# A change to a kernel

A Trainium2 kernel in raw Bass. Each change is traced through the code before it is run; then its result is given, and at the end why.

## The inputs

From the reference program:

~~~python
D_MODEL = 1024
BATCH = 1
SEQ = 1024
DEPTH = 2
N_MIXERS = 2
N_SB = (DEPTH + 1) // 2
N_MLA = DEPTH // 2
HEAD_DIM = 64
N_SB_HEADS = 12
N_MLA_HEADS = 12
MLA_Q_RANK = 768
MLA_KV_RANK = 256
MLA_NOPE = 64
MLA_ROPE = 32
MLA_QK = MLA_NOPE + MLA_ROPE
MLA_V = 64
N_MEM = 256
N_MEM_HEADS = 4
MEM_HEAD_DIM = 64
MEM_Q = N_MEM_HEADS * MEM_HEAD_DIM
MIX_WIDTH = N_SB_HEADS * HEAD_DIM + MEM_Q
SB_IN = 3 * N_SB_HEADS * HEAD_DIM + MEM_Q
MLA_IN = MLA_Q_RANK + MLA_KV_RANK + MLA_ROPE + MEM_Q
D_FF = -(-8 * D_MODEL // (3 * 256)) * 256
Q_BLOCK = 128
ROPE_THETA = 10000.0
EPS = 1e-6
kernel_name = "hybrid_stickbreak_mla_memory_swiglu"
_drawn_inputs = setup_inputs
def setup_inputs(seed: int = 0) -> dict:
    key = jax.random.key(seed)
    ks = iter(jax.random.split(key, 32))
    def w(shape, fan_in, extra=1.0):
        return jax.random.normal(next(ks), shape, jnp.float32) * (fan_in ** -0.5) * extra
    def gain(shape):
        return 1.0 + 0.05 * jax.random.normal(next(ks), shape, jnp.float32)
    res_scale = (2.0 * DEPTH) ** -0.5
    x = jax.random.normal(next(ks), (BATCH, SEQ, D_MODEL), jnp.float32)
    mem = jax.random.normal(next(ks), (BATCH, N_MEM, D_MODEL), jnp.float32)
    offset = jax.random.randint(next(ks), (BATCH, 1), 0, 1024, dtype=jnp.int32)
    positions = offset + jnp.arange(SEQ, dtype=jnp.int32)[None, :]
    return {
        "x": x,
        "mem": mem,
        "positions": positions,
        "ln_attn": gain((DEPTH, D_MODEL)),
        "w_out": w((DEPTH, MIX_WIDTH, D_MODEL), MIX_WIDTH, res_scale),
        "ln_mem": gain((DEPTH, D_MODEL)),
        "w_mem_kv": w((DEPTH, D_MODEL, 2 * MEM_Q), D_MODEL),
        "g_qn_mem": gain((DEPTH, MEM_HEAD_DIM)),
        "g_kn_mem": gain((DEPTH, MEM_HEAD_DIM)),
        "ln_ffn": gain((DEPTH, D_MODEL)),
        "w_ffn_gu": w((DEPTH, D_MODEL, 2 * D_FF), D_MODEL),
        "w_ffn_down": w((DEPTH, D_FF, D_MODEL), D_FF, res_scale),
        "sb_w_in": w((N_SB, D_MODEL, SB_IN), D_MODEL),
        "mla_w_in": w((N_MLA, D_MODEL, MLA_IN), D_MODEL),
        "mla_q_norm": gain((N_MLA, MLA_Q_RANK)),
        "mla_w_q_up": w((N_MLA, MLA_Q_RANK, N_MLA_HEADS * MLA_QK), MLA_Q_RANK),
        "mla_kv_norm": gain((N_MLA, MLA_KV_RANK)),
        "mla_w_kv_up": w((N_MLA, MLA_KV_RANK, N_MLA_HEADS * (MLA_NOPE + MLA_V)), MLA_KV_RANK),
        "mla_g_qn": gain((N_MLA, MLA_QK)),
        "mla_g_kn": gain((N_MLA, MLA_QK)),
    }
def setup_inputs(seed=0):
    import zlib
    import numpy as np
    out = dict(_drawn_inputs(seed))
    spreads = {}
    factors = {'ln_attn': 3.249,
     'ln_mem': 8.0,
     'g_qn_mem': 8.0,
     'g_kn_mem': 8.0,
     'mla_q_norm': 8.0,
     'mla_kv_norm': 8.0,
     'mla_g_qn': 8.0,
     'mla_g_kn': 8.0}
    for name, (base, spread) in spreads.items():
        noise = np.random.default_rng([zlib.crc32(name.encode()), seed]).standard_normal(out[name].shape)
        drawn = base * np.exp(spread * noise) if base else spread * noise
        out[name] = __import__('jax').numpy.asarray(drawn.astype(out[name].dtype))
    for name, factor in factors.items():
        out[name] = (out[name] * factor).astype(out[name].dtype)
    return out
~~~

## The kernel

This version passes the check below. Parts that the changes do not touch are left out, as marked.

~~~python
from contextlib import ExitStack
import concourse.bass as bass
import numpy as np
from concourse import mybir
P = 128
F32 = mybir.dt.float32
F32R = mybir.dt.float32r
I32 = mybir.dt.int32
ALU = mybir.AluOpType
ACT = mybir.ActivationFunctionType
AX = mybir.AxisListType.X
D = 1024
S = 1024
ND, NS = D // P, S // P
HALF = 512
DEPTH = 2
HD = 64
HEADS = 12
PAIRS = HEADS // 2
NOPE, ROPE = 64, 32
QK = NOPE + ROPE
Q_RANK, KV_RANK = 768, 256
MEM, MEM_HEADS = 256, 4
MEM_Q = MEM_HEADS * HD
FF = 2816
# ... lines 26 to 32 left out
CONST_AT = HT_AT + 2 * ND * S * 4
WORK_AT = CONST_AT + 5 * 1024
X_AT = 229344 - NS * D * 4
OPENING_AT = WORK_AT + 116 * 1024 + 128
OPENING_END = OPENING_AT + 10752
class Memory:
    def __init__(self, nc, at, end):
        self.nc, self.at, self.end = nc, at, end
    def __call__(self, name, shape, dtype=F32):
        size = int(np.prod(shape[1:])) * 4
        t = self.nc.alloc_sbuf_tensor_at(name, shape, dtype, offset=self.at)
        self.at += (size + 31) // 32 * 32
# ... lines 45 to 53 stand in the diff
    def __exit__(self, *exc):
        super().__exit__(*exc)
        if exc[0] is None:
            self.nc.clear_and_free_semaphores(self.semaphores)
            self.nc.all_engine_barrier()
# ... lines 59 to 64 left out
class Constants:
    def __init__(self, k, sem):
        self.k, self.t = k, [k["ident"], k["tmp_strict"], k["tmp_causal"], k["tmp_upper"], k["tmp_lower"]]
        self.filled, self.made, self.copied = sem("const_filled"), sem("const_made"), sem("const_copied")
# ... lines 69 to 76 left out
    def on_vector(self, dve):
# ... lines 78 to 81 left out
            if name == "strict":
                dve.tensor_copy(self.k[name][:, P:2 * P], self.t[n][:])
# ... lines 84 to 90 stand in the diff
    NH = ND // 2
    NU = NF
# ... lines 93 to 98 left out
    small = Memory(nc, WORK_AT + 104 * KB, WORK_AT + 104 * KB + 512)
# ... lines 100 to 155 left out
    QUARTERS = ((0, 0), (0, 1), (1, 0), (1, 1))
    LAST = NU - 1
# ... lines 158 to 164 stand in the diff
        (g_in, w_hi_done, w_lo_done, o_hi_done, o_lo_done, w_used, made, mixed, squared, root, inverse, normed, turned,
         b_raw_done, t1_made, t2_made, t3_made, t4_made, x_out) = (
# ... lines 167 to 173 left out
                             "hid_done"))
        left_out = {n: sem(f"left_out_{n}") for n in LEFT}
# ... lines 176 to 184 stand in the diff
        block = ctx.enter_context(nc.Block())
        def pairs(eng, step):
# ... lines 187 to 203 left out
        def wait_used(eng, g):
            p, i = divmod(g, NC)
            if i == NC - 1:
                eng.wait_ge(dn_made, 4 * (p + 1))
            else:
                eng.wait_ge(dn_used, (NC - 1) * p + i + 1)
        @block.sync
        def _(sp):
            def load_gu(i, b):
                sp.dma_start(raw[b][:], gu_rows[:, :, bass.ds(i * 2 * P + b * FF, 2 * P)]).then_inc(gu_in[b], 16)
            def keep(name, i):
                src = mixed_hid[name][:] if name in mixed_hid else hidden({"a11": 0, "a12": 2, "a22": 3, "s3": 1}[name])
                sp.dma_start(a_dram[bass.ds(i * P + LEFT.index(name) * NC * P, P), :], src).then_inc(left_out[name], 16)
# ... lines 217 to 219 left out
            def keep_sheared(i, n):
                sp.wait_ge(sheared, 4 * i + n + 1)
# ... lines 222 to 234 left out
            def load_left(g):
                p, i = divmod(g, NC)
                name = DOWN[p][0]
                if g >= RING:
                    sp.wait_ge(a_lo_done, g - RING + 1)
# ... lines 240 to 246 left out
            def load_down(g):
                p, i = divmod(g, NC)
                load_left(g)
                if p < 3:
                    if g >= RING:
                        sp.wait_ge(wd_hi_done, g - RING + 1)
# ... lines 253 to 258 left out
            def store(r, c, p, n):
                rows, cols = quarter(r, c)
# ... lines 261 to 273 stand in the diff
            sp.dma_start(w_raw[0][:, HALF:D], w_out[0:P, HALF:D]).then_inc(w_in[2], 16)
            for c in range(1, ND):
                if c >= 2:
                    sp.wait_ge(w_lo_done, w_split(c - 2))
                sp.dma_start(w_raw[c % 2][:], w_out[c * P:(c + 1) * P, :]).then_inc(w_in[c % 2], 16)
# ... lines 279 to 281 left out
            for t in range(NS):
                sp.dma_start(x[:, t, :], x_dram[t * P:(t + 1) * P, :]).then_inc(x_in[t], 16)
            with nc.allow_non_contiguous_dma("gain"):
                sp.dma_start(gcol[:], gain_columns(gain)).then_inc(g_in, 16)
            def keep_x(t):
                sp.wait_ge(mixed, 2 * (t + 1))
                sp.dma_start(x_att[t * P:(t + 1) * P, :], x[:, t, :]).then_inc(x_out, 16)
# ... lines 289 to 294 left out
            sp.wait_ge(made, 2 * NS)
# ... lines 296 to 306 left out
            for g in range(RING, NDOWN):
# ... lines 308 to 314 left out
                for m in range(4):
                    for (r, c), at in (((0, 0), 5 + 2 * m), ((0, 1), 23 + m), ((1, 1), 27 + m), ((1, 0), 33 + m)):
                        if g == at:
                            t, cols = 4 * r + m, quarter(r, c)[1]
                            sp.dma_start(x[:, t, cols], x_att[t * P:(t + 1) * P, cols]).then_inc(x_back[r, c], 16)
# ... lines 320 to 323 left out
                if early and g == 5 * NC + 6:
                    sp.wait_ge(summed["t4"], NC)
                    early.load(nc, sp)
                if early and g == 6 * NC + 1:
                    early.load_weights(nc, sp, 3)
                    early.load_gains(nc, sp)
            store(1, 1, 5, 2)
# ... lines 331 to 337 stand in the diff
                u = 2 * i + b
                a11, a12 = stationary(0, b), stationary(1, b)
# ... lines 340 to 354 left out
            def shear(i, n, first):
# ... lines 356 to 362 left out
                if n >= 2:
                    pool.wait_ge(sheared, 4 * i + (1, 3)[n - 2])
                if name in mixed_hid:
                    pool.wait_ge(left_out[name], 16 * i + 16)
                pool.tensor_tensor(out, left, right, op).then_inc(sheared, 1)
# ... lines 368 to 384 left out
            def lower_right(g):
                p, i = divmod(g, NC)
                pool.wait_ge(wd_hi_done, g + 1)
                pool.tensor_tensor(wd_lo[g % RING][:], held[HELD_AT[DOWN[p][1]]][i][:], as_f32(wd_hi[g % RING][:]),
                                   ALU.subtract).then_inc(wd_lo_done, 1)
# ... lines 390 to 406 left out
        def _(act):
# ... lines 408 to 480 left out
            for h, arrived in ((0, w_in[0]), (1, w_in[2])):
                cols = slice(h * HALF, (h + 1) * HALF)
# ... lines 483 to 778 left out
        def _(pe):
# ... lines 780 to 834 left out
            def mix_part(n, c, first, last):
                t, half = n // 2, n % 2
                cols, rows = slice(half * HALF, (half + 1) * HALF), slice(t % 4 * P, (t % 4 + 1) * P)
# ... lines 838 to 893 left out
            for g in range(NDOWN):
                down(g)
# ... lines 896 to 902 stand in the diff
        low_mem = low_mem or mem
        self.lag, self.np, self.query_scale = lag, lag + 1, query_scale
# ... lines 905 to 908 left out
        self.o_tmp = mem(f"{tag}_o_tmp", [HD, HALF])
        self.o_out = [mem(f"{tag}_o_out{s}", [HD, HALF]) for s in range(2)]
# ... lines 911 to 913 left out
        (self.scores_made, self.raw_max, self.nmax_done, self.exp_done, self.inv_done, self.rows_done,
         self.turned, self.hi_done, self.split_done, self.pv_made, self.tmp_done, self.out_done) = (
# ... lines 916 to 922 stand in the diff
        if plan is None:
            plan = [6] + [min(self.ns, 4 * n + 6 + 4 * (j + 1) // blocks_of(half)) for n, (h, half) in enumerate(jobs)
# ... lines 925 to 952 left out
        self.opening, steps = steps, []
# ... lines 954 to 1046 left out
    def dve(self, dve, steps, turn=0, extra=None, ready=None):
        for kind, *step in steps:
# ... lines 1049 to 1082 left out
            elif kind == "E":
                n = step[0]
                dve.wait_ge(self.tmp_done, turn * self.nj + n + 1)
                dve.wait_ge(self.stored[n % 2], 16 + 16 * (turn * (self.nj // 2) + n // 2))
# ... lines 1087 to 1090 left out
    def begin(self, sp):
        for s in (self.pv_made, self.out_done):
            sp.sem_inc(s, 1)
        for s in self.stored:
            sp.sem_inc(s, 16)
    def sync(self, sp, turn=0):
# ... lines 1097 to 1105 stand in the diff
    return ap.unsqueeze(1).broadcast_to([P, n, w])
class MemoryTiles:
    PIECES = 4
    def __init__(self, nc, tag, raws):
        KB = 1024
        def place(name, at, shape, dtype=F32, base=WORK_AT):
            return Memory(nc, base + int(at * KB), 229344)(f"{tag}_{name}", shape, dtype)
        self.xn, self.junk = place("xn", 0, [P, 4, D]), place("junk", 16, [P, D])
        self.early_junk = place("early_junk", 100, [P, D])
        self.mem_x = place("mem_x", 22, [P, MEM // P, D], F32, HT_AT)
        self.raw = [place(f"raw{n}", at, [P, 2, 2 * MEM_Q], F32, base) for n, (base, at) in enumerate(raws)]
        self.wkv_hi = [place(f"wkv_hi{n}", at, [P, 2, 2 * MEM_Q], F32R) for n, at in enumerate((52, 56, 60, 72))]
        self.wkv_lo = [place(f"wkv_lo{n}", at, [P, 2, 2 * MEM_Q], F32R) for n, at in enumerate((76, 80, 84, 88))]
        self.wq_raw = place("wq_raw", 44, [P, ND, MEM_Q])
        self.wq_hi, self.wq_lo = place("wq_hi", 64, [P, ND, MEM_Q], F32R), place("wq_lo", 92, [P, ND, MEM_Q], F32R)
        small = Memory(nc, WORK_AT + 104 * KB, X_AT)
        self.ss, self.std, self.rstd = (small(f"{tag}_{n}", [P, NS]) for n in ("ss", "std", "rstd"))
        self.mss, self.mstd, self.mrstd = (small(f"{tag}_{n}", [P, MEM // P]) for n in ("mss", "mstd", "mrstd"))
        self.gcol, self.mcol = small(f"{tag}_gcol", [P, ND]), small(f"{tag}_mcol", [P, ND])
        self.small = small
class EarlyMemory:
    def __init__(self, tiles, mem_dram, w_kv, ln, ln_mem):
        self.m, self.mem_dram, self.ln, self.ln_mem = tiles, mem_dram, ln, ln_mem
        self.rows = w_kv.rearrange("(c p) n -> p c n", p=P)
    def enter(self, sem):
        self.m_in, self.w_in = [sem(f"em_in{t}") for t in range(2)], [sem(f"ew_in{n}") for n in range(4)]
# ... lines 1132 to 1135 left out
    def load_weights(self, nc, sp, n):
        if n >= 3:
            sp.wait_ge(self.w_lo_done, n - 2)
        sp.dma_start(self.m.raw[n][:], self.rows[:, 2 * n:2 * n + 2, :]).then_inc(self.w_in[n], 16)
    def load(self, nc, sp):
        for t in range(2):
            sp.dma_start(self.m.mem_x[:, t, :], self.mem_dram[t * P:(t + 1) * P, :]).then_inc(self.m_in[t], 16)
        for n in range(3):
            self.load_weights(nc, sp, n)
    def load_gains(self, nc, sp):
        with nc.allow_non_contiguous_dma("gains"):
            sp.dma_start(self.m.mcol[:], gain_columns(self.ln_mem)).then_inc(self.g_in, 16)
            sp.dma_start(self.m.gcol[:], gain_columns(self.ln)).then_inc(self.g_in, 16)
# ... lines 1149 to 1165 left out
    def upper_weights(self, act, n):
        act.wait_ge(self.w_in[n], 16)
# ... lines 1168 to 1184 left out
        dve.wait_ge(self.root, 1)
        dve.reciprocal(self.m.rstd[:, 0:4], self.m.std[:, 0:4]).then_inc(self.inverse, 1)
# ... lines 1187 to 1193 stand in the diff
    NM = MEM // P
    NKH, NB, RING = NM * MEM_HEADS, MEM_Q // P, 3
# ... lines 1196 to 1199 left out
    k_hh = place("k_hh", 28, [P, MEM_HEADS, MEM], F32R)
    k_ll = place("k_ll", 32, [P, MEM_HEADS, MEM], F32R)
    v = place("v", 36, [P, NM, MEM_HEADS, 2 * HD], F32R)
# ... lines 1203 to 1205 left out
    rq = place("rq", 75.5, [P, NS * MEM_HEADS])
    small = m.small
    hss, hstd, hrstd = (small(f"{tag}_{n}", [P, NKH]) for n in ("hss", "hstd", "hrstd"))
    q_std, few, heads = small(f"{tag}_q_std", [P, NS * MEM_HEADS]), small(f"{tag}_few", [P, 1]), small(f"{tag}_heads", [P, 2])
# ... lines 1210 to 1214 left out
    with Phase(nc) as ctx:
        sem = lambda n: ctx.semaphore(f"{tag}_{n}")
        x_in = [sem(f"x_in{t}") for t in range(NS)] if x_dram is not None else None
        m_in, w_in, wq_in = [sem(f"m_in{t}") for t in range(NM)], [sem(f"w_in{n}") for n in range(4)], sem("wq_in")
# ... lines 1219 to 1228 left out
        constants = None if early else Constants(k, sem)
# ... lines 1230 to 1232 left out
        turns = [(a, t) for a in range(2) for t in range(NM)]
# ... lines 1234 to 1241 left out
        def _(sp):
            if not early:
                for t in range(NM):
                    sp.dma_start(mem_x[:, t, :], mem_dram[t * P:(t + 1) * P, :]).then_inc(m_in[t], 16)
                for t in range(4):
                    sp.dma_start(x[:, t, :], x_dram[t * P:(t + 1) * P, :]).then_inc(x_in[t], 16)
                for n in range(4):
                    sp.dma_start(m.raw[n][:], kv_rows[:, 2 * n:2 * n + 2, :]).then_inc(w_in[n], 16)
                with nc.allow_non_contiguous_dma("gains"):
                    sp.dma_start(m.mcol[:], gain_columns(ln_mem)).then_inc(col_in, 16)
                    sp.dma_start(m.gcol[:], gain_columns(ln)).then_inc(col_in, 16)
                for t in range(4, NS):
                    sp.dma_start(x[:, t, :], x_dram[t * P:(t + 1) * P, :]).then_inc(x_in[t], 16)
            sp.dma_start(m.wq_raw[:], q_rows).then_inc(wq_in, 16)
            sp.dma_start(gk[:], g_k.partition_broadcast(P)).then_inc(g_in, 16)
# ... lines 1257 to 1262 stand in the diff
                constants.on_pool(pool)
                for n in range(4):
# ... lines 1265 to 1424 left out
        def _(pe):
# ... lines 1426 to 1438 left out
            def project(u, c):
# ... lines 1440 to 1445 left out
                cols = slice(b * P, (b + 1) * P)
# ... lines 1447 to 1504 left out
    mem = Memory(nc, WORK_AT + 40 * KB, WORK_AT + 71 * KB)
    with Phase(nc) as ctx:
        jobs = [(h, half) for h in range(MEM_HEADS) for half in range(2)]
# ... lines 1508 to 1520 stand in the diff
        rq_of = lambda n: rq[:].rearrange("p (t h) -> p t h", h=MEM_HEADS)[:, 4 * jobs[n][1]:4 * jobs[n][1] + 4, jobs[n][0]]
        four_of = lambda ap: ap.rearrange("p (i m) -> p i m", m=MEM)
        block = ctx.enter_context(nc.Block())
        @block.sync
        def _(sp):
            ahead.load(sp)
            for n, (h, half) in enumerate(jobs):
# ... lines 1528 to 1535 stand in the diff
                for i in ahead.at.get(n, ()):
                    ahead.lower(pool, i)
# ... lines 1538 to 1646 left out
class Ahead:
    def __init__(self, raw, hi, lo, sources, at):
        self.raw, self.hi, self.lo, self.sources, self.at = raw, hi, lo, sources, at
        self.count = len(sources)
# ... lines 1651 to 1665 left out
class StickTiles:
    def __init__(self, nc, tag):
        def place(name, at, shape, dtype=F32):
            return Memory(nc, WORK_AT + int(at * 1024), 229344)(f"{tag}_{name}", shape, dtype)
        self.stage = [place(f"{n}32", 4 * i, [P, S]) for i, n in enumerate("qkv")]
        self.q_st, self.k_hh = place("q_st", 12, [P, 2, S], F32R), place("k_hh", 20, [P, 2, S], F32R)
        self.k_ll, self.v = place("k_ll", 128, [P, 2, S], F32R), place("v", 71, [P, NS, 2, HD])
        self.raw = [place(f"raw{i}", 92 + 4 * i, [P, ND, P]) for i in range(3)]
        self.w_hi = [place(f"w_hi{i}", 104 + 4 * i, [P, ND, P], F32R) for i in range(3)]
        self.w_lo = [place(f"w_lo{i}", 116 + 4 * i, [P, ND, P], F32R) for i in range(3)]
    def stage_out(self, dve, what, half, bank):
        dst, cols = self.stage["qkv".index(what)], slice(half * HALF, (half + 1) * HALF)
# ... lines 1678 to 1680 left out
    def upper_half(self, dve, half, part):
        cols = slice(half * HALF, (half + 1) * HALF)
# ... lines 1683 to 1691 left out
    def upper_keys(self, act, half, part):
        cols, r = slice(half * HALF, (half + 1) * HALF), slice((part - 1) * HD, part * HD)
# ... lines 1694 to 1696 left out
    def lower_half(self, dve, half, part):
        cols = slice(half * HALF, (half + 1) * HALF)
# ... lines 1699 to 1707 left out
    def repeat_lower(self, dve, half, h):
        cols = slice(half * HALF, (half + 1) * HALF)
# ... lines 1710 to 1715 left out
class FirstPair:
    UNITS = [("q", 1), ("k", 1), ("v", 1), ("q", 0), ("k", 0), ("v", 0)]
    def __init__(self, tiles, ahead, ht, bank):
        self.t, self.ahead, self.ht, self.bank = tiles, ahead, ht, bank
        self.pe_at = {3 + i: (i // 2, i % 2) for i in range(12)}
        self.dve_at = {4: [0], 6: [1], 7: ["h0"], 8: [2], 9: ["h1"], 10: [3], 11: ["h2"], 12: [4], 13: ["h3"], 14: [5]}
    def enter(self, ctx, tag):
        self.filled, self.emptied, self.split_hi, self.lowered = (
            ctx.semaphore(f"{tag}_{n}") for n in ("filled", "emptied", "split_hi", "lowered"))
    def pe(self, pe, at):
        if at in self.pe_at:
# ... lines 1727 to 1730 left out
            i, cols = "qkv".index(what), slice(half * HALF, (half + 1) * HALF)
            pe.wait_ge(self.ahead.lo_done, i + 1)
# ... lines 1733 to 1755 left out
class LatentKeys:
    def __init__(self, nc, tag, ahead, wk, ht, bank):
        KB = 1024
        self.ahead, self.wk, self.ht, self.bank, self.tag = ahead, wk, ht, bank, tag
        self.k32 = Memory(nc, WORK_AT + int(129.5 * KB), 229344)(f"{tag}_k32", [P, NS, KV_RANK])
        self.k_rope = Memory(nc, WORK_AT + 128 * KB, 229344)(f"{tag}_k_rope", [P, NS, ROPE])
        self.pe_at = {3: 0, 5: 1, 7: 2, 9: 3, 11: 4, 13: 5, 14: 6, 15: 7}
        self.dve_at = {4: (0,), 6: (1,), 8: (2,), 10: (3,), 12: (4,), 14: (5,), 15: (6, 7)}
    def enter(self, ctx, tag):
        self.made, self.copied = ctx.semaphore(f"{tag}_k_made"), ctx.semaphore(f"{tag}_k_copied")
    def unit(self, pe, t):
# ... lines 1767 to 1769 left out
        for c in range(ND):
            if t == 0:
                pe.wait_ge(self.ahead.lo_done, c + 1)
            last = product3(pe, self.bank[:, 0:width], self.ht["hi"][:, c, r], self.ht["lo"][:, c, r],
# ... lines 1774 to 1776 left out
        if at in self.pe_at:
            self.unit(pe, self.pe_at[at])
    def dve(self, dve, at):
        for t in self.dve_at.get(at, ()):
# ... lines 1781 to 1787 stand in the diff
    raw, w_hi, w_lo = tiles.raw, tiles.w_hi, tiles.w_lo
    NA, NR, NW, NZ = 4, 6, 3, 6
    above = Memory(nc, WORK_AT + 136 * 1024, 229344)
# ... lines 1791 to 1795 left out
    o_out = [(mem if s else high)(f"{tag}_o_out{s}", [P, HALF]) for s in range(2)]
# ... lines 1797 to 1817 left out
    HEADS = heads_through[-1]
# ... lines 1819 to 1849 left out
    with Phase(nc) as ctx:
        sem = lambda n: ctx.semaphore(f"{tag}_{n}")
        w_in = [sem(f"w_in{i}") for i in range(3)]
        w_hi_done = [sem(f"w_hi_done{i}") for i in range(3)]
        w_lo_done = [sem(f"w_lo_done{i}") for i in range(3)]
        (filled, emptied, split_hi, split_done, scores_made, abs_done, exp_done, soft_done, sp_done, run_added,
         run_hi_done, run_split, sums_made, weight_done, pv_made, out_done, lowered, keys_hi) = (
# ... lines 1857 to 1863 stand in the diff
                eng.wait_ge(sem, n)
        def pairs(eng, step):
            for g in range(PAIRS - 1):
                for t in range(NB):
                    step(t, g, False)
            for t in range(NB + LAG_PV + 1):
                step(t, PAIRS - 1, True)
# ... lines 1871 to 1873 left out
        def _(sp):
            def load(i, g):
                sp.dma_start(raw[i][:], rows[:, :, g * P + i * SB_Q:g * P + i * SB_Q + P]).then_inc(w_in[i], 16)
            def store(g):
                for n, c in enumerate((1, 0)):
                    sp.wait_ge(out_done, 2 * g + n + 1)
                    sp.dma_start(ot_dram[g * P:(g + 1) * P, c * HALF:(c + 1) * HALF], o_out[n][:]).then_inc(stored[n], 16)
            for done, count in ((filled, F0 - 1), (emptied, F0 - 1), (split_hi, 1), (lowered, 3), (split_done, 1), (keys_hi, 2)):
                sp.sem_inc(done, count)
            for i in range(3):
                sp.sem_inc(w_in[i], 16)
# ... lines 1885 to 1888 left out
            for g in range(PAIRS):
                for i in range(3):
                    if g + 2 < PAIRS:
                        sp.wait_ge(w_lo_done[i], g + 2)
# ... lines 1893 to 1899 stand in the diff
                pool.wait_ge(w_hi_done[i], g + 1)
                ins = pool.tensor_tensor(w_lo[i][:, c:c + 2, :], raw[i][:, c:c + 2, :], as_f32(w_hi[i][:, c:c + 2, :]),
# ... lines 1902 to 1922 left out
        def _(act):
            def upper(i, g):
                act.wait_ge(w_in[i], 16 * (g + 1))
                act.activation(w_hi[i][:], raw[i][:], ACT.Copy).then_inc(w_hi_done[i], 1)
            def values(half):
                tiles.values(act, half, bank).then_inc(emptied, 1)
# ... lines 1929 to 1941 left out
            def upper_keys(half, part):
                tiles.upper_keys(act, half, part).then_inc(keys_hi, 1)
# ... lines 1944 to 2067 left out
        def _(pe):
            def project(what, half, chunks, g, bank=bank):
                i, cols = "qkv".index(what), slice(half * HALF, (half + 1) * HALF)
# ... lines 2071 to 2166 left out
    mem = Memory(nc, WORK_AT, WORK_AT + 27 * 1024)
# ... lines 2168 to 2170 left out
def latent_inputs(nc, tag, k, w_dram, q_gain, kv_gain, positions, g_q, g_k, ht, cq, ckv, table, k_rot, k_ss, q_eps, at, psum, keys, ring, opening, w_q_up, w_kv_up):
    H = ROPE // 2
    NQ, NK = Q_RANK // P, KV_RANK // P
# ... lines 2174 to 2186 left out
    turns = [(g, c) for g in range(2) for c in range(NK)]
    units = [(b, half) for b in range(NQ) for half in range(2)]
    columns = lambda half: slice(half * HALF, (half + 1) * HALF)
    with Phase(nc) as ctx:
        sem = lambda n: ctx.semaphore(f"{tag}_{n}")
# ... lines 2192 to 2307 left out
        def _(act):
# ... lines 2309 to 2343 left out
            for half in range(2):
                act.activation(table[:, half * HALF:(half + 1) * HALF], psum[4 + half][:], ACT.Copy).then_inc(table_out, 1)
# ... lines 2346 to 2351 left out
        def _(pe):
# ... lines 2353 to 2387 left out
            pe.wait_ge(q_summed, 10)
            for t in range(NS):
# ... lines 2390 to 2396 stand in the diff
    G, HT, H = NS * 2, NS // 2, ROPE // 2
    wq = {n: [mem(f"{tag}_wq_{n}{h}", [P, NQ, P], F32R) for h in range(2)] for n in ("hi", "lo")}
    wk_raw, wq_raw, wk = opening[0], opening[3], {"hi": opening[1], "lo": opening[2]}
    k32 = mem(f"{tag}_k32", [P, G, P])
    qt = {"hi": mem(f"{tag}_qt_hi", [P, 2, S], F32R)}
    q32 = Memory(nc, mem.at, 229344)(f"{tag}_q32", [P, 2, S])
# ... lines 2403 to 2405 left out
    q_dev, q_ln, q_y, q_a, q_b, rq = (mem(f"{tag}_{n}", [P, G]) for n in ("q_dev", "q_ln", "q_y", "q_a", "q_b", "rq"))
# ... lines 2407 to 2409 left out
    mem = Memory(nc, OPENING_END, 229344)
# ... lines 2411 to 2418 left out
    tiles = lambda n: slice(HT * n, HT * (n + 1))
# ... lines 2420 to 2424 left out
    extras = {0: ["q 0 0", "q 0 1"], 1: ["v1", "q 0 2"], 3: ["kv 0"], 4: ["kv 1"], 5: ["kv 2", "ksum 0"],
# ... lines 2426 to 2431 left out
    plan = [9, 9, 9, 9, 10, 10, 11, 12, 12, 12, 13, 14, 15, 16, 17, 18, 18, 20, 20, 21, 22, 22, 23, 24, 25]
    LAG = 2
    units = lambda steps: [s for s in steps if s.split()[0] in ("kv", "kturn", "ss", "rq") or s[:2] == "q " and s.endswith(" 0")]
    UNITS, FIRST_UNITS = units([s for tau in sorted(extras) for s in extras[tau]]), units(OPENING)
    with Phase(nc) as ctx:
        def scores(pe, h, tile, out):
            rows, keys = slice(tile * P, (tile + 1) * P), (tile + 1) * P
            for at_key in range(0, keys, HALF):
                cols = slice(at_key, min(at_key + HALF, keys))
                product3(pe, out[:, cols], qt["hi"][:, h, rows], qt["lo"][:, h, rows],
                         kt["hi"][:, h, cols], kt["lo"][:, h, cols], True, cols.stop < keys)
            return pe.matmul(out[:, rows], k["ident_r"][:], k["causal"][:], start=False, stop=True, skip_group_check=True)
        at_ = Attend(nc, ctx, f"{tag}a", low, psum, k, halves,
# ... lines 2445 to 2451 stand in the diff
         v_hi, v_split, made_ones) = (
# ... lines 2453 to 2457 left out
        block = ctx.enter_context(nc.Block())
        bank = psum[7]
        opening_banks = {s: psum[(7, 6, 5, 4)[n % 4]] for n, s in enumerate(FIRST_UNITS)}
        opening = []
# ... lines 2462 to 2474 left out
        def _(sp):
# ... lines 2476 to 2489 left out
            with nc.allow_non_contiguous_dma("gains"):
                sp.dma_start(gcol[0:NOPE, 0:1], g_k[0:NOPE].unsqueeze(1)).then_inc(g_in, 16)
            load(1)
            with sp.Fori(0, PAIRS - 2) as g:
                load(g + 2)
                at_.sync(sp, g)
            for h in range(2):
                sp.wait_ge(wq_lo[h], PAIRS)
                load_queries(h, PAIRS - 1)
            sp.wait_ge(wk_lo, PAIRS)
# ... lines 2500 to 2506 stand in the diff
                pool.wait_ge(v_hi, n + 1)
# ... lines 2508 to 2519 left out
            def square_keys(n, g):
                pool.wait_ge(kv_out, NS // 2 * g + 2 * (n + 1))
# ... lines 2522 to 2647 left out
        def _(dve):
# ... lines 2649 to 2656 left out
            def prepare(dve, what, g):
# ... lines 2658 to 2690 left out
                elif kind == "kturn":
# ... lines 2692 to 2694 left out
                    cols = columns(half)
# ... lines 2696 to 2708 left out
        def _(pe):
# ... lines 2710 to 2789 left out
            at_.pe(pe, opening, 0, lambda pe, what, g: prepare(pe, what, 0), ready)
            for unit in FIRST_UNITS[-4:]:
                released(unit, 0)
            at_.pe(pe, at_.first_steps, 0, lambda pe, what, g: prepare(pe, what, g + 1), ready, values_ready)
# ... lines 2794 to 2799 stand in the diff
        psum = {b: banks[:, b, :] for b in range(8)}
        psum["pair"] = [banks[:, 2 * i:2 * i + 2, :].rearrange("p a b -> p (a b)") for i in range(2)]
        x_mid = nc.dram_tensor("x_mid", (S, D), F32, kind="Internal").ap()
        ot_dram = nc.dram_tensor("attention_out_t", (D, S), F32, kind="Internal").ap()
        x_att = nc.dram_tensor("x_att", (S, D), F32, kind="Internal").ap()
        a_dram = nc.dram_tensor("hidden_rows", (7 * FF // 2, HALF), F32, kind="Internal").ap()
        k, mem = {}, Memory(nc, CONST_AT, WORK_AT)
# ... lines 2807 to 2809 left out
        mem = Memory(nc, WORK_AT, X_AT)
        for n in ("strict", "causal", "upper", "lower"):
            k["tmp_" + n] = mem("tmp_" + n, [P, P])
        mem = Memory(nc, HT_AT, CONST_AT)
        ht = {h: mem(f"ht_{h}", [P, ND, S], F32R) for h in ("hi", "lo")}
# ... lines 2815 to 2820 stand in the diff
            w_in = (a["sb_w_in"] if layer == 0 else a["mla_w_in"])[0]
            q_mem_at = w_in.shape[1] - MEM_Q
            chunks = w_in.rearrange("(c p) n -> p c n", p=P)
            if layer == 0:
                tiles = StickTiles(nc, f"{tag}s")
                ahead = Ahead(*([t[:] for t in kind] for kind in (tiles.raw, tiles.w_hi, tiles.w_lo)),
                              [chunks[:, :, i * SB_Q:i * SB_Q + P] for i in range(3)], {0: [0], 1: [1], 2: [2]})
                work = FirstPair(tiles, ahead, ht, psum[7])
            else:
                weights = latent_weights(nc, f"{tag}i")
                place = lambda n, at, dt=F32: Memory(nc, WORK_AT + at * 1024, 229344)(f"{tag}i_{n}", [P, ND, P], dt)
                wq_ring = ([place(f"wq_raw{i}", 92 + 4 * i) for i in range(2)], [place(f"wq_hi{i}", 100 + 4 * i, F32R) for i in range(2)],
                           [place(f"wq_lo{i}", 108 + 4 * i, F32R) for i in range(2)])
                ahead = Ahead(*([t[:, c, :] for c in range(ND)] + [w[:] for w in ws] for t, ws in zip(weights, wq_ring)),
                              [chunks[:, c, Q_RANK:Q_RANK + KV_RANK + ROPE] for c in range(ND)] +
                              [chunks[:, :, b * P:(b + 1) * P] for b in range(2)],
# ... lines 2837 to 2845 stand in the diff
                ckv = {h: mem(f"ckv_{h}", [P, KV_RANK // P, S], F32R) for h in ("hi", "lo")}
                k_rot = mem("k_rot", [P, NS, ROPE])
                k_ss, q_eps = mem("k_ss", [P, NS]), mem("q_eps", [P, NS])
                table = mem("rope_table", [P, S])
                place = Memory(nc, OPENING_AT, OPENING_END)
                opening = [place(f"{tag}a_wk_{n}", [P, KV_RANK // P, 2 * P], dt) for n, dt in (("raw", F32), ("hi", F32R), ("lo", F32R))]
                opening.append([place(f"{tag}a_wq_raw{h}", [P, Q_RANK // P, QK]) for h in range(2)])
# ... lines 2853 to 2865 stand in the diff
def kernel(**inputs):
    import numpy as _np
# ... lines 2868 to 2880 left out
~~~

## The check

Each version is built for the chip and then run in the instruction-level simulator with its race detector on. The run must end, and the outputs must be finite and agree with the reference within bounds. A version can fail by a data race, a semaphore race, a deadlock, NaN or inf, wrong values, a read of memory that it has not written, or a refusal by the build. The simulator fills memory that was never written with NaN and refuses most reads of bytes that still belong to an earlier tile.

## Change 1, to the kernel above

~~~diff
--- before.py
+++ after.py
@@ -45,9 +45,9 @@
         assert self.at <= self.end, (name, self.at, self.end)
         return t
 class Phase(ExitStack):
-    def __init__(self, nc):
+    def __init__(self, nc, kept=()):
         super().__init__()
-        self.nc, self.semaphores = nc, []
+        self.nc, self.semaphores = nc, list(kept)
     def semaphore(self, name):
         self.semaphores.append(self.nc.alloc_semaphore(name))
         return self.semaphores[-1]
@@ -84,7 +84,7 @@
         last.then_inc(self.copied, 1)
 def gain_columns(gain):
     return gain.rearrange("(c p) -> p c", p=P)
-def project_and_swiglu(nc, tag, k, x, x_dram, x_att, a_dram, ot_dram, w_out, gain, w_gu, w_down, psum, store_to, early):
+def project_and_swiglu(nc, tag, k, x, x_dram, x_att, a_dram, ot_dram, w_out, gain, w_gu, w_down, psum, store_to, early, x_stored, heads_stored, heads_count, kept):
     KB = 1024
     def place(name, at, shape, dtype=F32, base=WORK_AT, end=X_AT):
         return Memory(nc, base + int(at * KB), end)(f"{tag}_{name}", shape, dtype)
@@ -158,7 +158,7 @@
     def hidden(q):
         fq, h = QUARTERS[q]
         return hid[:, fq, h * HALF:(h + 1) * HALF]
-    with Phase(nc) as ctx:
+    with Phase(nc, () if early else kept) as ctx:
         sem = lambda n: ctx.semaphore(f"{tag}_{n}")
         x_in = [sem(f"x_in{t}") for t in range(NS)]
         w_in, o_in = [sem(f"w_in{s}") for s in range(3)], [sem(f"o_in{s}") for s in range(6)]
@@ -176,9 +176,9 @@
         a_in = [sem(f"a_in{r}") for r in range(RING)]
         x_back = {(r, c): sem(f"x_back{r}{c}") for r in range(2) for c in range(2)}
         d_in = {n: [sem(f"{n}_in{r}") for r in range(RING)] for n in ("b11", "b21", "b22", "b12")}
-        sheared, a_hi_done, a_lo_done, wd_hi_done, wd_lo_done, dn_used, dn_made, d1_done, added, stored = (
+        sheared, a_hi_done, a_lo_done, wd_hi_done, wd_lo_done, dn_used, dn_made, d1_done, added = (
             sem(n) for n in ("sheared", "a_hi_done", "a_lo_done", "wd_hi_done", "wd_lo_done", "dn_used", "dn_made", "d1_done",
-                             "added", "stored"))
+                             "added"))
         summed = {n: sem(f"{n}_summed") for n in ("t1", "t2", "t3", "t4")}
         if early:
             early.enter(sem)
@@ -261,13 +261,16 @@
                 for m in range(4):
                     t = 4 * r + m
                     sp.wait_ge(added, nth_add[p, m, n])
-                    sp.dma_start(store_to[t * P:(t + 1) * P, cols], x[:, t, cols]).then_inc(stored, 16)
+                    sp.dma_start(store_to[t * P:(t + 1) * P, cols], x[:, t, cols]).then_inc(x_stored, 16)
             for name in ("s1", "s2", "s3", "s4"):
                 sp.sem_inc(left_out[name], 16)
             def load_rows(q):
                 r, c = divmod(q, ND)
                 if q >= 6:
                     sp.wait_ge(o_lo_done, q - 5)
+                if q == PAIRS - 1:
+                    for stored in heads_stored:
+                        sp.wait_ge(stored, heads_count)
                 sp.dma_start(o_raw[q % 6][:], ot_dram[c * P:(c + 1) * P, r * HALF:(r + 1) * HALF]).then_inc(o_in[q % 6], 16)
             sp.dma_start(w_raw[0][:, 0:HALF], w_out[0:P, 0:HALF]).then_inc(w_in[0], 16)
             load_rows(0)
@@ -331,7 +334,8 @@
             store(1, 0, 6, 0)
             if early:
                 early.loaded(sp)
-            sp.wait_ge(stored, 16 * 4 * 4)
+            else:
+                sp.wait_ge(x_stored, 16 * 4 * 4)
         @block.gpsimd
         def _(pool):
             def sums(i, b, first):
@@ -896,7 +900,7 @@
 class Attend:
     def __init__(self, nc, ctx, tag, mem, psum, k, jobs, keys_of, blocks_of, causal, scores, values, store,
                  rows_mem, ring, score_banks, out_banks=(6, 7), plan=None, extras={}, lag=1, wrap=False, low_mem=None,
-                 query_scale=None):
+                 query_scale=None, stored=()):
         self.nc, self.k, self.jobs, self.causal, self.ring = nc, k, jobs, causal, ring
         self.keys_of, self.blocks_of, self.scores, self.values, self.store = keys_of, blocks_of, scores, values, store
         self.p = [[rows_mem(f"{tag}_p{n}_{i}", [P, keys_of(4 * jobs[n][1] + i)]) for i in range(4)] for n in range(ring)]
@@ -916,7 +920,7 @@
             ctx.semaphore(f"{tag}_{n}") for n in (
                 "scores_made", "raw_max", "nmax_done", "exp_done", "inv_done", "rows_done", "turned",
                 "hi_done", "split_done", "pv_made", "tmp_done", "out_done"))
-        self.stored = [ctx.semaphore(f"{tag}_stored{s}") for s in range(2)]
+        self.stored = stored
         self.ns, self.nj = 4 * len(jobs), len(jobs)
         self.first = [sum(blocks_of(half) for _, half in jobs[:n]) for n in range(len(jobs) + 1)]
         self.nt = self.first[-1]
@@ -1097,9 +1101,8 @@
         for n, (h, half) in enumerate(self.jobs):
             sp.wait_ge(self.out_done, 1 + turn * self.nj + n + 1)
             sp.dma_start(self.store(h, half, turn), self.o_out[n % 2][:]).then_inc(self.stored[n % 2], 16)
-    def finish(self, sp, turns=1):
-        for s in range(2):
-            sp.wait_ge(self.stored[s], 16 + 16 * turns * (self.nj // 2))
+    def stores(self, turns):
+        return 16 + 16 * turns * (self.nj // 2)
 def wide(ap, n, w):
     return ap.unsqueeze(2).broadcast_to([P, n, w])
 def rows_of(ap, n, w):
@@ -1187,7 +1190,7 @@
     def normalise(self, act, t, x):
         act.wait_ge(self.inverse, 1)
         act.activation(self.m.xn[:, t, :], x[:, t, :], ACT.Copy, scale=self.m.rstd[:, t:t + 1]).then_inc(self.normed, 1)
-def memory_heads(nc, tag, k, m, early, x, x_dram, ln, mem_dram, ln_mem, w_kv, g_q, g_k, w_q, ht, psum, ot_dram, ahead, work):
+def memory_heads(nc, tag, k, m, early, x, x_dram, ln, mem_dram, ln_mem, w_kv, g_q, g_k, w_q, ht, psum, ot_dram, ahead, work, stored, x_stored):
     KB = 1024
     def place(name, at, shape, dtype=F32):
         return Memory(nc, WORK_AT + int(at * KB), X_AT)(f"{tag}_{name}", shape, dtype)
@@ -1257,6 +1260,8 @@
             with nc.allow_non_contiguous_dma("gains"):
                 for a in range(2):
                     sp.dma_start(gq[a * HD:(a + 1) * HD, 0:1], g_q.unsqueeze(1)).then_inc(g_in, 16)
+            if x_stored is not None:
+                sp.wait_ge(x_stored, 16 * 4 * 4)
         @block.gpsimd
         def _(pool):
             if not early:
@@ -1508,13 +1513,14 @@
         NJ, NP = len(jobs), 4
         p = [mem(f"{tag}a_p{s}", [P, 4, MEM]) for s in range(2)]
         pt_hi, pt_lo = [mem(f"{tag}a_pt_hi{s}", [P, HALF], F32R) for s in range(NP)], [mem(f"{tag}a_pt_lo{s}", [P, HALF], F32R) for s in range(NP)]
-        o_tmp, o_out = mem(f"{tag}a_o_tmp", [HD, HALF]), [mem(f"{tag}a_o_out{s}", [HD, HALF]) for s in range(2)]
+        o_tmp = mem(f"{tag}a_o_tmp", [HD, HALF])
+        top = Memory(nc, WORK_AT + 67 * KB, 229344)
+        o_out = [top(f"{tag}a_o_out{s}", [HD, HALF]) for s in range(2)]
         raw_nmx, nmx, rsum, rinv = ([mem(f"{tag}a_{n}{s}", [P, 4]) for s in range(2)] for n in ("raw_nmx", "nmx", "rsum", "rinv"))
         sem = lambda n: ctx.semaphore(f"{tag}a_{n}")
         scores_made, raw_max, nmax_done, exp_done, inv_done, rows_done, turned, hi_done, split_done, pv_made, tmp_done, out_done = (
             sem(n) for n in ("scores_made", "raw_max", "nmax_done", "exp_done", "inv_done", "rows_done", "turned", "hi_done",
                              "split_done", "pv_made", "tmp_done", "out_done"))
-        stored = [sem(f"stored{s}") for s in range(2)]
         ahead.enter(ctx, f"{tag}n")
         work.enter(ctx, f"{tag}w")
         s_ps, t_ps, o_ps = psum["pair"], [psum[4], psum[5]], psum[6]
@@ -1528,8 +1534,6 @@
                 sp.wait_ge(out_done, n + 1)
                 sp.dma_start(ot_dram[SB_Q + h * HD:SB_Q + (h + 1) * HD, half * HALF:(half + 1) * HALF],
                              o_out[n % 2][:]).then_inc(stored[n % 2], 16)
-            for s in range(2):
-                sp.wait_ge(stored[s], 16 * (NJ // 2))
         @block.gpsimd
         def _(pool):
             for n in range(NJ):
@@ -1781,7 +1785,7 @@
             dve.wait_ge(self.made, t + 1)
             dve.tensor_copy(self.k32[:, t, :], self.bank[:, 0:KV_RANK])
             dve.tensor_copy(self.k_rope[:, t, :], self.bank[:, KV_RANK:KV_RANK + ROPE]).then_inc(self.copied, 1)
-def stick_breaking(nc, tag, k, w_in_dram, ht, psum, ot_dram, tiles):
+def stick_breaking(nc, tag, k, w_in_dram, ht, psum, ot_dram, tiles, stored, memory_stored):
     mem = Memory(nc, WORK_AT + 28 * 1024, WORK_AT + 71 * 1024)
     high = Memory(nc, WORK_AT + 75 * 1024, WORK_AT + 92 * 1024)
     q_st, k_hh, k_ll, v, stage = tiles.q_st, tiles.k_hh, tiles.k_ll, tiles.v, tiles.stage
@@ -1857,7 +1861,6 @@
             sem(n) for n in ("filled", "emptied", "split_hi", "split_done", "scores_made", "abs_done", "exp_done",
                              "soft_done", "sp_done", "run_added", "run_hi_done", "run_split", "sums_made",
                              "weight_done", "pv_made", "out_done", "lowered", "keys_hi"))
-        stored = [sem(f"stored{s}") for s in range(2)]
         block = ctx.enter_context(nc.Block())
         def wait(eng, sem, n):
             if n > 0:
@@ -1893,7 +1896,7 @@
                         load(i, g + 2)
                 store(g)
             for s in range(2):
-                sp.wait_ge(stored[s], 16 * PAIRS)
+                sp.wait_ge(memory_stored[s], 16 * MEM_HEADS)
         @block.gpsimd
         def _(pool):
             def lower(i, c, g):
@@ -2390,7 +2393,7 @@
                 last = pe.matmul(psum[4][:, 2 * t:2 * t + 2], q_sum[t // 4][:, t % 4 * P:(t % 4 + 1) * P], ones[:], start=True,
                                  stop=True, skip_group_check=True)
             last.then_inc(ss_made, 1)
-def latent_heads(nc, tag, k, w_q_up, w_kv_up, g_k, cq, ckv, table, k_rot, k_ss, q_eps, at, psum, ot_dram, opening):
+def latent_heads(nc, tag, k, w_q_up, w_kv_up, g_k, cq, ckv, table, k_rot, k_ss, q_eps, at, psum, ot_dram, stored, opening):
     mem = Memory(nc, at, 229344)
     low = Memory(nc, HT_AT, CONST_AT)
     NQ, NK = Q_RANK // P, KV_RANK // P
@@ -2445,7 +2448,7 @@
                      lambda tile: (tile + 1) * P, lambda half: 4 * half + 4, True, scores,
                      lambda h, j: v[:, h, j, :],
                      lambda h, half, g: ot_dram[bass.ds(g * P + h * HD, HD), half * HALF:(half + 1) * HALF],
-                     low, 4, psum["pair"], (6,), plan, extras, LAG, True, mem, lambda h, tile: rq[:, NS * h + tile:NS * h + tile + 1])
+                     low, 4, psum["pair"], (6,), plan, extras, LAG, True, mem, lambda h, tile: rq[:, NS * h + tile:NS * h + tile + 1], stored)
         sem = lambda n: ctx.semaphore(f"{tag}_{n}")
         (g_in, wk_in, wk_hi, wk_lo, kv_made, kv_out, k_squared, k_sums, k_logs, k_guess, k_chain, k_scale, k_normed, k_rope_done, k_turned, k_hi,
          k_split, q_made, q_scaled, q_squared, q_hi, q_split, ss_made, ss_out, ss_turned, q_chain, q_read, q_logs, q_guess, q_scale,
@@ -2500,7 +2503,6 @@
             load_keys(PAIRS - 1)
             for g in range(PAIRS - 2, PAIRS):
                 at_.sync(sp, g)
-            at_.finish(sp, PAIRS)
         @block.gpsimd
         def _(pool):
             def lower_values(h, n):
@@ -2794,6 +2796,7 @@
             with pe.Fori(1, PAIRS - 1) as g:
                 at_.pe(pe, at_.steps, g, lambda pe, what, g: prepare(pe, what, g + 1), ready, values_ready)
             at_.pe(pe, at_.closing, PAIRS - 1, None, ready, values_ready)
+    return at_.stores(PAIRS)
 def build(nc, a, out):
     with ExitStack() as ctx:
         banks = ctx.enter_context(nc.psum_tensor("banks", [P, 8, HALF], F32))
@@ -2815,6 +2818,8 @@
         x = Memory(nc, X_AT, 229344)("x", [P, NS, D])
         memory = [MemoryTiles(nc, f"l{layer}m", [(base, at) for at in places]) for layer, (base, places) in
                   enumerate(((WORK_AT, (92, 96, 64, 68)), (HT_AT, (30, 34, 38, 30))))]
+        kept = [nc.alloc_semaphore(f"l{layer}_{n}_stored{s}") for layer in range(DEPTH) for n in ("memory", "heads") for s in range(2)]
+        kept += [nc.alloc_semaphore(f"l{layer}_x_stored") for layer in range(DEPTH)]
         for layer in range(DEPTH):
             tag = f"l{layer}"
             x_dram = a["x"].rearrange("b s d -> (b s) d") if layer == 0 else x_mid
@@ -2837,9 +2842,11 @@
                               {0: range(4), 1: range(4, 8), 3: [8], 5: [9]})
                 work = LatentKeys(nc, f"{tag}i", ahead, weights, ht, psum[7])
             memory_heads(nc, f"{tag}m", k, memory[layer], layer > 0, x, x_dram if layer == 0 else None, a["ln_attn"][layer], a["mem"][0], a["ln_mem"][layer], a["w_mem_kv"][layer], a["g_qn_mem"][layer],
-                         a["g_kn_mem"][layer], w_in[:, q_mem_at:], ht, psum, ot_dram, ahead, work)
+                         a["g_kn_mem"][layer], w_in[:, q_mem_at:], ht, psum, ot_dram, ahead, work, kept[4 * layer:4 * layer + 2],
+                         kept[8] if layer else None)
             if layer == 0:
-                stick_breaking(nc, f"{tag}s", k, w_in, ht, psum, ot_dram, tiles)
+                stick_breaking(nc, f"{tag}s", k, w_in, ht, psum, ot_dram, tiles, kept[2:4], kept[0:2])
+                heads_count = 16 * PAIRS
             else:
                 mem = Memory(nc, WORK_AT, 229344)
                 cq = {h: mem(f"cq_{h}", [P, Q_RANK // P, S], F32R) for h in ("hi", "lo")}
@@ -2853,13 +2860,13 @@
                 latent_inputs(nc, f"{tag}i", k, w_in[:, 0:q_mem_at], a["mla_q_norm"][0], a["mla_kv_norm"][0],
                               a["positions"], a["mla_g_qn"][0], a["mla_g_kn"][0], ht, cq, ckv, table, k_rot,
                               k_ss, q_eps, mem.at, psum, work, wq_ring, opening, a["mla_w_q_up"][0], a["mla_w_kv_up"][0])
-                latent_heads(nc, f"{tag}a", k, a["mla_w_q_up"][0], a["mla_w_kv_up"][0], a["mla_g_kn"][0],
-                             cq, ckv, table, k_rot, k_ss, q_eps, mem.at, psum, ot_dram, opening)
+                heads_count = latent_heads(nc, f"{tag}a", k, a["mla_w_q_up"][0], a["mla_w_kv_up"][0], a["mla_g_kn"][0],
+                             cq, ckv, table, k_rot, k_ss, q_eps, mem.at, psum, ot_dram, kept[6:8], opening)
             project_and_swiglu(nc, f"{tag}f", k, x, x_dram, x_att, a_dram, ot_dram, a["w_out"][layer], a["ln_ffn"][layer],
                                a["w_ffn_gu"][layer], a["w_ffn_down"][layer], psum,
                                x_mid if layer == 0 else out.rearrange("b s d -> (b s) d"),
                                EarlyMemory(memory[1], a["mem"][0], a["w_mem_kv"][1], a["ln_attn"][1], a["ln_mem"][1])
-                               if layer == 0 else None)
+                               if layer == 0 else None, kept[8 + layer], kept[4 * layer + 2:4 * layer + 4], heads_count, kept)
 _INS = ["x", "mem", "positions", "ln_attn", "w_out", "ln_mem", "w_mem_kv", "g_qn_mem", "g_kn_mem", "ln_ffn", "w_ffn_gu",
         "w_ffn_down", "sb_w_in", "mla_w_in", "mla_q_norm", "mla_w_q_up", "mla_kv_norm", "mla_w_kv_up", "mla_g_qn",
         "mla_g_kn"]
~~~

### Trace

1. The diff, hunk by hunk.
- `Phase` takes `kept`, a list of semaphores it clears at exit.
- `project_and_swiglu` gains `x_stored, heads_stored, heads_count, kept`. Its own `stored` goes, stores of x increment `x_stored`, and `load_rows` waits on the heads' stores at q == 5. The final wait stays only without `early`.
- `Attend` takes `stored` from outside, and `finish` becomes `stores(turns)`, a count.
- `memory_heads` takes `stored` and `x_stored`, and its sync engine waits for `x_stored`. `o_out` moves to WORK_AT + 67 KB. The closing wait on `stored` goes.
- `stick_breaking` swaps its closing wait on its own stores for one on `memory_stored`.
- `latent_heads` drops `at_.finish` and returns the count.
- `build` allocates ten kept semaphores and passes slices.

2. `Phase`. The phase of `project_and_swiglu` is given `() if early else kept`. Layer 0 has `early`, so it clears nothing kept, and layer 1 clears all ten once. The other phases do not clear kept semaphores, so counts survive from phase to phase. Indices: memory of layer 0 is kept[0:2], heads of layer 0 kept[2:4], memory of layer 1 kept[4:6], heads of layer 1 kept[6:8], x kept[8] and kept[9]. The slices `kept[4 * layer:4 * layer + 2]` and `kept[4 * layer + 2:4 * layer + 4]` name these correctly.

3. Counts.
- Stick: one store per slot per pair, six pairs, so 96. `heads_count = 16 * PAIRS` = 96, and the printed `sem_inc` list in stick does not touch `stored`.
- Latent: `begin` adds 16, and four jobs (two heads, two halves) store twice per slot per turn. `stores(6)` = 16 + 16·6·2 = 208, matching.
- Memory: eight jobs, four stores per slot, 64. `16 * MEM_HEADS` = 64.
- x: 16 stores of 16 give 256 = `16 * 4 * 4`. All reachable.

4. Does `load_rows` read rows of the heads before they land? Rows c = 0..4 are loaded before the wait at q == 5. In `Attend`, step E waits `stored[n % 2]` at 16 + 16·(turn·2 + n//2). At turn 5, n = 0 the threshold is 176, so all ten earlier stores of that slot have landed, and n = 1 does it for the other slot. Rows of pairs 0 to 4 are therefore complete before the phase ends. Row 5 is the last pair, and the q == 5 wait covers it before its load. For stick the corresponding wait of the writer of `o_out` is in left-out lines, so that half stays open. Whether the project phase overwrites the heads' `o_out` while the last store reads it depends on left-out addresses too.

5. x. Layer 0 leaves stores from `x` to `x_mid` in flight. Layer 1's `memory_heads` only reads `x` in the printed lines (`x_dram` is None and `normalise` writes `xn`). Its sync engine waits kept[8] ≥ 256 before the phase ends. Layer 1's project, which loads `x_mid` into `x`, comes after that. The wait closes this.

6. The move of `o_out` inside `memory_heads`. From 40 KB: `p` 2 × 4 KB to 48, `pt_hi` 8 KB to 56, `pt_lo` 8 KB to 64, `o_tmp` 2 KB to 66, eight [P, 4] tiles of 32 bytes to 66.25 KB. `o_out` is at 67..69 and 69..71, free of these and ending where `tiles.v` begins at 71.

7. The removed wait, layer 0. The stores of jobs 6 and 7 may still read 67..71 KB when `stick_breaking` starts, whose `mem` runs from 28 to 71 KB. Which tiles lie in the top 4 KB is in left-out lines, and no guess is made. The DRAM side is waited: `sp.wait_ge(memory_stored[s], 16 * MEM_HEADS)` on kept[0:2], before project reads rows from SB_Q on.

8. The removed wait, layer 1. Which line waits on kept[4:6] at 64? `memory_heads` gets them as `stored` and no longer waits at its end. `latent_inputs` receives no semaphore from the list. `latent_heads` receives kept[6:8]. Project receives kept[6:8] as `heads_stored`, kept[9] as `x_stored`, and the whole list only for `Phase` to clear. Reuse of `o_out` inside the memory phase can order only the earlier stores: job 7 needs job 5's store, so jobs 6 and 7 stay unwaited. So no passed name carries a wait for the last two memory stores of layer 1.

9. Does something else order them? Later DMAs go out on the same sync queue. The Trainium skill's DMA page states that completion is not FIFO per issuing engine and that a DMA that reads what an earlier DMA wrote must wait on the completion semaphore. `all_engine_barrier` orders engines, and the page says the data landing is known only by the full increment. The waits on kept[6:8] come only after `latent_inputs`.

10. First collision, in SBUF. Layer 1 builds `mem = Memory(nc, WORK_AT, 229344)`: `cq` hi and lo, 6·1024·4 = 24 KB each, to 48 KB; `ckv` hi and lo 8 KB each, to 64; `k_rot` 8·32·4 = 1 KB to 65; `k_ss` and `q_eps` 32 bytes each; then `table` [P, S], 4096 bytes, from 65 KB + 64 to 69 KB + 64. The memory `o_out0` occupies 67..69 KB and `o_out1` begins at 69 KB. In `latent_inputs`, `act.activation(table[:, half * HALF:(half + 1) * HALF], psum[4 + half][:], ACT.Copy)` writes both halves. Half 1 covers 67 KB + 64 to 69 KB + 64, exactly bytes that the stores of jobs 6 and 7 read. No wait on these stores' own semaphores orders the write with these reads. That is likely a data race.

11. Second possible collision, in DRAM. Layer 1's `load_rows` for c = 6, 7 reads `ot_dram` rows from SB_Q = 768 on, written by those memory stores (h = 3, both halves, land in c = 7). No wait on kept[4:6] precedes the read. Third, `clear_and_free_semaphores` clears kept[4:6] with no wait on their last increments, which may be a semaphore fault met at the very end.

12. Weighing. Counts, indices and the x path hold. The last two layer 1 memory stores lost their only wait, and the earliest likely consequence is the write of `table` over `o_out` while the unwaited stores may read it. The clear at the end ranks behind it, and wrong values would need the DMA to be really late. The layer 0 tail in stick remains possible but unseen, and would be the same kind. The forecast is a failure by a data race.

Verdict before the run: it fails with a data race (chance of passing: 7 in 100).

### Result

The version read memory that it had not written, or went out of bounds.

~~~text
RuntimeError: Attempt to read data for sbuf tensor l1ma_o_out1_12922 (id: 358) accessed memory that's potentially conflicting with
  - l1i_freq_13739 (line 43, 
~~~

## Trying a fix

Steps 8 and 10 found it: `l1ma_o_out1` (id: 358) is still being read by a layer 1 memory store when `l1i_freq` conflicts, not the predicted `table`. Line 43 belongs to the `l1i_freq` allocation; the message is cut there. A closing wait for layer 1 covers every tile.

~~~diff
--- before.py
+++ after.py
@@ -1535,4 +1535,7 @@
                 sp.dma_start(ot_dram[SB_Q + h * HD:SB_Q + (h + 1) * HD, half * HALF:(half + 1) * HALF],
                              o_out[n % 2][:]).then_inc(stored[n % 2], 16)
+            if early:
+                for s in range(2):
+                    sp.wait_ge(stored[s], 16 * (NJ // 2))
         @block.gpsimd
         def _(pool):
~~~

Eight jobs put four stores on each slot, so 64 is reachable. The wait precedes the phase's end, hence `latent_inputs`, the reads of `ot_dram` and the final clear. Layer 0 keeps its deferred wait, and the heads' last stores keep theirs. No space moves. The risk is a hidden conflict of the layer 1 heads' `o_out` with project tiles at unprinted addresses, or an unreported one in layer 0. A pass is more likely. Chance of passing: 77 in 100.

The patched version passed the check.

The run confirms that the patched version passes; it was not run on a chip. The patch cures the fault: layer 1's last memory stores land before the phase ends. It gives up their overlap with `latent_inputs`, so that part of the change is taken back, while layer 0, the heads and x keep their deferred waits. The printed code shows no other place that must be mended. The lines that place `l1i_freq`, and those that place most tiles of `stick_breaking`, are left out: the overlap with `l1i_freq` is known from the message, and the safety of layer 0 is here judged from the passing run.

## Why change 1 failed

The rule that decides the case is from the Trainium skill's DMA page: short of the completion of a later DMA on the same queue and engines, only the full completion increment shows that a DMA issued by the sync engine, as these stores are, is done, its reads of SBUF included. It follows that the end of a phase, whose `all_engine_barrier` orders engines and does not wait for that count, does not replace it. In this run the check showed the fault by refusing a read whose bytes may belong to another tile. Before the change, the closing loop `sp.wait_ge(stored[s], 16 * (NJ // 2))` protected both buffers and their rows in `ot_dram`. On a chip a later write into those bytes could be stored as attention output.

The trace in hindsight. Step 8 holds and decides the case. Steps 10 and 12 went wrong in ranking: they followed only the write of `table` and took the checker to report the pair as a race, though the check also names a refused read over another tile's bytes. New tiles placed over a buffer whose DMA may be pending made a refused read the nearer forecast.

Step 10's arithmetic for `table` stands, though only the first 64 bytes of `o_out1` are in half 1 and the rest is job 6's `o_out0`. Step 11's DRAM read and clear come with no wait on kept[4:6] in the printed code, and no run reported them; the wait in the patched version comes before both. Step 7's layer 0 tail remains in the patched version, since `if early:` skips it, and that version passed.

To carry over. When a wait on output stores issued by the sync engine is moved out of a phase, check for each layer that some later wait on that same semaphore, or on a later DMA of the same queue and engines, precedes the first compute write over the store's SBUF source, the first read of the rows it stored and the clear of the semaphore; where the overlap is with a new tile, this check can report it as a read of another tile's bytes instead of a race.
